# A change to a kernel

A Trainium2 kernel in raw Bass. Each change is traced through the code before it is run; then its result is given, and at the end why.

## The inputs

From the reference program:

~~~python
D_MODEL = 1024
BATCH = 1
SEQ = 512
DEPTH = 2
HEAD_DIM = 64
N_HEADS = 16
D_MIX = N_HEADS * HEAD_DIM
N_HEADS_A = 8
N_KV_A = 2
WINDOW = 128
N_HEADS_B = 4
MOBA_BLOCK = 256
MOBA_TOPK = 3
N_HEADS_C = 4
C_KV_LATENT = 128
N_IDX_HEADS = 4
IDX_DIM = 64
DSA_TOPK = 256
D_FF = 2816
N_BUCKETS = 32
MAX_DISTANCE = 128
RMS_EPS = 1e-6
Q_BLOCK = 128
A_Q = N_HEADS_A * HEAD_DIM
A_KV = N_KV_A * HEAD_DIM
B_QKV = N_HEADS_B * HEAD_DIM
C_Q = N_HEADS_C * HEAD_DIM
C_QIDX = N_IDX_HEADS * IDX_DIM
COL_SIZES = (A_Q, A_KV, A_KV, B_QKV, B_QKV, B_QKV, C_Q, C_KV_LATENT, C_QIDX, IDX_DIM, N_IDX_HEADS)
D_IN = A_Q + 2 * A_KV + 3 * B_QKV + C_Q + C_KV_LATENT + C_QIDX + IDX_DIM + N_IDX_HEADS
N_A_LAYERS = DEPTH // 2
N_B_LAYERS = DEPTH - N_A_LAYERS
A_HEADS = 8
A_HEAD_DIM = D_MODEL // A_HEADS // 2
B_HEADS = 16
B_HEAD_DIM = D_MODEL // B_HEADS
CONV_WIDTH = 3
SUBLN_EPS = 1e-5
NEG_INF = -1e30
_drawn_inputs = setup_inputs
def setup_inputs(seed=0):
    out = dict(first_inputs(seed))
    for name, value in second_inputs(seed + 1).items():
        if name != "x":
            out[name + "_2"] = value
    return out
def setup_inputs(seed=0):
    import zlib
    import numpy as np
    out = dict(_drawn_inputs(seed))
    spreads = {}
    factors = {'a_lam_q1_2': 3.794, 'a_lam_k1_2': 3.22, 'b_f_2': 25.896, 'b_norm_pre_2': 6.304}
    for name, (base, spread) in spreads.items():
        noise = np.random.default_rng([zlib.crc32(name.encode()), seed]).standard_normal(out[name].shape)
        drawn = base * np.exp(spread * noise) if base else spread * noise
        out[name] = __import__('jax').numpy.asarray(drawn.astype(out[name].dtype))
    for name, factor in factors.items():
        out[name] = (out[name] * factor).astype(out[name].dtype)
    return out
~~~

## The kernel

This version passes the check below. Parts that the changes do not touch are left out, as marked.

~~~python
import math
from contextlib import ExitStack
import numpy as np
import concourse.bass as bass
from concourse import mybir
T, D, F, P = 512, 1024, 2816, 128
DEPTH, HD = 2, 64
KT, NT = D // P, T // P
FB = F // P
HALVES = 2
FH = FB // HALVES
BUCKETS, MAX_DIST, WINDOW = 32, 128, 128
D_IN, D_KVF = 2244, 2064
HA, HB, HC, HI = 8, 4, 4, 4
# ... lines 15 to 20 left out
SPAN = T + P
# ... lines 22 to 38 left out
def t5_onehot(window):
# ... lines 40 to 44 left out
    hot = np.zeros((BUCKETS + 1, SPAN), np.float32)
    hot[bucket, np.arange(SPAN)] = 1.0 / SCALE
    hot[BUCKETS] = np.where((dist < 0) | (dist >= window), MASKED / SCALE, 0.0)
    return hot
def program(nc, A, out, stages):
# ... lines 50 to 64 left out
    MIX = {n: i for i, n in enumerate(n for n in stages if n[:3] == "mix")}
    N_HEADS = {"mix_0": 16, "mix_1": 16, "diff": 8, "fox": 16}
# ... lines 67 to 79 left out
    CHAINED = ("diff", "conv_0", "fox", "conv_1")
# ... lines 81 to 110 left out
    for n in stages:
        if n in N_HEADS:
            JOB[n], HEAD[n], OUTB[n], VT_FIRST[n] = jobs, heads, KT * len(OUTB), turned
            jobs, heads, turned = jobs + 16, heads + N_HEADS[n], turned + (4 if n in MIX else KT)
    PL_FIRST = {n: 16 * i for i, n in enumerate(n for n in stages if n[:3] in ("mix", "fox"))}
    FF = {n: FB * i for i, n in enumerate(n for n in stages if n[:3] in ("ffn", "con"))}
    CV = {n: FB * i for i, n in enumerate(n for n in stages if n[:4] == "conv")}
    ctx = ExitStack()
    with ctx:
# ... lines 120 to 128 left out
        def sem(name):
            return ctx.enter_context(nc.semaphore(name))
        xres = put("xres", [P, KT, T])
        h_hi, h_lo = (put(n, [P, KT, T], dt=f32r) for n in ("h_hi", "h_lo"))
# ... lines 133 to 143 left out
        act_hi = put("act_hi", [P, FH, T], big_at, f32r)
        act_lo = put("act_lo", [P, FH, T], big_at + 4 * FH * T, f32r)
# ... lines 146 to 185 left out
        ssq, rms, rstd = put("ssq", [P, T]), put("rms", [P, T]), put("rstd", [P, T])
        ident, ones = put("ident", [P, P]), put("ones", [P, P])
# ... lines 188 to 192 left out
        brow = [put(f"brow{i}", [16, SPAN], bias_at + 4 * SPAN * (2 + i)) for i in range(3)]
# ... lines 194 to 212 left out
        bank = [ctx.enter_context(nc.psum_tensor(f"bank{i}", [P, T], f32)) for i in range(8)]
# ... lines 214 to 217 left out
        STATB, OUT = bank[2], bank[7]
# ... lines 219 to 226 left out
        mm_done = sem("mm_done")
# ... lines 228 to 232 left out
        tab_mm, tab_row, tab_dram, tab_back = sem("tab_mm"), sem("tab_row"), sem("tab_dram"), sem("tab_back")
# ... lines 234 to 236 left out
        tok_step, tok_spread = sem("tok_step"), sem("tok_spread")
        sum_ready, rms_ready, rstd_ready = sem("sum_ready"), sem("rms_ready"), sem("rstd_ready")
        t_ready, hhi_ready, h_ready = sem("t_ready"), sem("hhi_ready"), sem("h_ready")
# ... lines 240 to 244 left out
        acthi_ready, act_ready = sem("acthi_ready"), sem("act_ready")
# ... lines 246 to 267 left out
        def softmax_job(stage, n):
            if stage.startswith("mix"):
                if n < HA:
                    h, lo = n, HD * (n % 2)
# ... lines 272 to 274 left out
                if n < HA + HB:
                    h = n - HA
                    lo = HD * (h % 2)
# ... lines 278 to 280 left out
                lo = HD * (h % 2)
                return dict(q=proj[lo:lo + HD, QC + h // 2, :], k=k_sp[lo:lo + HD, :], window=False, sparse=h,
                            bias=lambda i, h=h: (bias_far[:, HB + h, T - P:T] if i == 0 else
                                                 pen_bias[h % 2][:, off(i):off(i + 1)]))
            if stage == "diff":
                h, lo = n // 2, HD * (n % 2)
                return dict(q=proj[lo:lo + HD, h, :], k=proj[lo:lo + HD, KT + h, :], window=False,
                            bias=lambda i, h=h: bias_diff[:, h, T - P * (i + 1):T])
            lo = HD * (n % 2)
            return dict(q=proj[lo:lo + HD, 2 * KT + n // 2, :], k=proj[lo:lo + HD, n // 2, :], window=False, decay=n,
                        bias=lambda i: causal[:, T - P * (i + 1):T])
        def keys(job, i):
            first = P * max(0, i - 1) if job["window"] else 0
            return first, P * (i + 1) - first
# ... lines 295 to 325 left out
        TABLES = [(table, onehot[1], HA), (table, onehot[0], 16), (table2, onehot[0], 8)]
        out_units = {n: BASE[n] + len(UNITS[kind(n)]) - KT for n in stages}
        BEFORE = {b: a for a, b in NEXT.items()} | {stages[0]: None}
# ... lines 329 to 331 left out
        SQUARES = {n: acc for n in CHAINED}
        CONV_FF = {n: sum(FB for m in stages[:i] if kind(m) == "conv") for i, n in enumerate(stages)}
        def wait_x(eng, stage, k):
            if stage is None:
                eng.wait_ge(bank_free[k % 2], k // 2 + 1)
            elif stage in X_FIRST:
                eng.wait_ge(x_done, X_FIRST[stage] + k + 1)
# ... lines 339 to 346 stand in the diff
            def load(c, src, j=None):
                nk, cols = UNIT[c]
                if c >= 2:
                    sp.wait_ge(lo_ready, c - 1 if j is None else c - 1 + 2 * j)
                elif j is not None:
# ... lines 352 to 355 left out
            def ff(name, up_a, up_b, down):
                for hf in range(HALVES):
                    c = BASE[name] + 30 * hf
                    first = hf * FH * P
                    with sp.Fori(1 if c == 0 else 0, FH) as j:
                        for s, w in enumerate((up_a, up_b)):
                            load(c + s, w[:, :, DS(first + P * j, P)], j)
                    c += 2 * FH
                    with sp.Fori(0, KT // 2) as j:
                        for s in range(2):
                            load(c + s, down[:, hf * FH:(hf + 1) * FH, DS(2 * P * j + P * s, P)], j)
# ... lines 367 to 398 left out
            for name in stages:
# ... lines 400 to 404 left out
                elif kind(name) == "mix":
# ... lines 406 to 410 left out
                elif kind(name) == "diff":
                    columns(c, kview(A["a_w_qkv_2"], 0), 3 * KT)
                    columns(c + 3 * KT, kview(A["a_w_o_2"], 0), KT)
                elif kind(name) == "fox":
# ... lines 415 to 419 left out
                elif kind(name) == "conv":
# ... lines 421 to 427 left out
        def _(pool):
# ... lines 429 to 436 left out
            chain(nc.gpsimd.memset(ones[:, :], 1.0))
# ... lines 438 to 454 left out
            def store_bias_rows():
                for r, (_, _, heads) in enumerate(TABLES):
                    pool.wait_ge(tab_row, 2 * r + 2)
                    pool.dma_start(brow_one[r].ap(), brow[r][heads - 8:heads, :]).then_inc(tab_one, 16)
# ... lines 459 to 465 stand in the diff
                src = bass.AP(brow_d[r].ap().tensor, T - 1 - (width - P), [[SPAN - 1, P], [P * SPAN, 8], [1, width]])
                pool.dma_start(dst, src).then_inc(tab_back, 16)
            def normalise(stage, v):
# ... lines 469 to 488 left out
            for name in stages:
                if name in POOL_SUM:
                    sum_squares(lambda k: wait_x(pool, before, k), xres)
                if name in MIX:
                    if MIX[name] == 0:
                        pool.wait_ge(tab_dram, 16 * 8 * len(TABLES))
# ... lines 495 to 511 left out
                if name == "diff":
                    pool.wait_ge(tab_dram, 16 * 8 * len(TABLES))
# ... lines 514 to 547 left out
        def _(act):
            def hi(c, j=0, also=None):
                if c >= len(UNIT):
                    return
                nk, cols = UNIT[c]
                if also is not None:
                    act.wait_ge(*also)
                if c >= 2:
                    act.wait_ge(mm_done, c - 1 + 2 * j)
                act.wait_ge(raw_full[c % 2], 16 * (c // 2 + 1) + 16 * j)
                nc.scalar.activation(w_hi[c % 2][:, 0:nk, 0:cols], raw[c % 2][:, 0:nk, 0:cols],
                                     ACT.Copy).then_inc(hi_ready, 1)
            def root(name, n):
                nc.scalar.activation(spare[:, :], eps_c[:, :], ACT.Sqrt)
                if ROOT[name]:
                    act.wait_ge(rstd_ready, ROOT[name])
                act.wait_ge(sum_ready, STAT[name] + 1)
                nc.scalar.activation(rms[:, :], STATB[:, :], ACT.Sqrt, bias=eps_c[:, 0:1],
                                     scale=1.0 / n).then_inc(rms_ready, 1)
            def h_high(name, k):
# ... lines 568 to 570 left out
                if name in USED:
                    if k < KT - 1:
                        act.wait_ge(h_used, USED[name] + k + 1)
                    else:
                        act.wait_ge(mm_done, LAST_USE[name] + 1)
                nc.scalar.activation(h_hi[:, k, :], xres[:, k, :], ACT.Copy, scale=gain(g, l, k)).then_inc(hhi_ready, 1)
# ... lines 577 to 594 left out
            def half_root(event, n, half):
                if half == 0:
                    act.wait_ge(rstd_ready, ROOT[event])
                    act.wait_ge(sum_first, HALF_ROOT[event] + 1)
                else:
                    act.wait_ge(sum_ready, STAT[event] + 1)
                nc.scalar.activation(rms[:, HALF[half]], STAT_HALF[half], ACT.Sqrt, bias=eps_c[:, 0:1],
                                     scale=1.0 / n).then_inc(rms_ready if half else rms_first, 1)
            def finish(name):
# ... lines 604 to 607 left out
                hi(c)
                half_root("post_" + name, D, 0)
                half_square(name, 1, 0)
                hi(c + 1)
# ... lines 612 to 623 left out
            def squared_input(name):
                for k in range(KT):
                    h_high(name, k)
                    nc.scalar.activation(SQUARES[name][:, k, :], xres[:, k, :], ACT.Square).then_inc(sq_ready, 1)
            def act_high(jj):
                nc.scalar.activation(act_hi[:, DS(jj, 1), :], prod[:, :].rearrange("p (o n) -> p o n", o=1),
                                     ACT.Copy).then_inc(acthi_ready, 1)
            def down_parts(c, name, halves=False):
                with act.Fori(0, KT // 2 - 1) as j:
                    hi(c + 2, j)
                    hi(c + 3, j)
                if halves:
                    return
                hi(c + KT)
# ... lines 638 to 641 left out
                hi(c + KT + 1)
                if follow:
                    h_high(follow, KT - 1)
            def gated_ff(name):
                for hf in range(HALVES):
                    c = BASE[name] + 30 * hf
                    def pair(j):
# ... lines 649 to 654 left out
                        else:
                            hi(at + 2, jj)
                            hi(at + 3, jj, also=product)
# ... lines 658 to 668 stand in the diff
                def tap(dst, src, ch):
                    nc.scalar.activation(dst[:, :], src[:, :], ACT.Identity, bias=conv[:, l, 3, DS(ch, 1)],
                                         scale=conv[:, l, 2, DS(ch, 1)]).then_inc(tap_ready, 1)
                for hf in range(HALVES):
                    c = BASE[name] + 30 * hf
                    cv = CV[name] + FH * hf
                    lead = 2 if hf == 0 else 1
                    def pair(j, first=False):
                        at, jj = (c + 2 * j, 0) if isinstance(j, int) else (c + 2 * lead, j - lead)
                        if not first:
# ... lines 679 to 684 left out
                        else:
                            hi(at + 2, jj, also=made_g)
                        if not first:
                            act_high(j - 1)
                        tap(tap_g, scaled_g, hf * FH + j)
                        if early and first:
                            hi(at + 4)
                        if early:
                            act.wait_ge(*made_v)
                        else:
                            hi(at + 3, jj, also=made_v)
                        tap(tap_v, scaled_v, FB + hf * FH + j)
                        act.wait_ge(conv_done, 2 * cv + 1 + 2 * j)
                        nc.scalar.activation(gated[:, :], tap_g[:, :], ACT.Gelu_apprx_tanh).then_inc(gelu_ready, 1)
                        if early and first:
                            hi(at + 5)
                    for j in range(lead):
                        pair(j, first=(j == 0))
                    with act.Fori(lead, FH - 1) as j:
                        pair(j)
                    pair(FH - 1)
                    act.wait_ge(prod_ready, cv + FH)
                    act_high(FH - 1)
                    down_parts(c + 2 * FH, None, halves=hf == 1)
# ... lines 709 to 748 left out
            def head_out(stage, v):
# ... lines 750 to 754 left out
                elif v % 2:
                    act.wait_ge(pv_done, g + 1)
                    nc.scalar.activation(h_hi[:, v // 2, :], OUT[:, :], ACT.Copy).then_inc(ohi_ready, 1)
# ... lines 758 to 764 left out
            def sub_high(v):
                act.wait_ge(sub_norm, v + 1)
                nc.scalar.activation(h_hi[:, v, :], proj[:, 2 * KT + v, :], ACT.Copy).then_inc(ohi_ready, 1)
# ... lines 768 to 793 left out
                        exps(stage, v + 3)
                    if v + 1 < n:
                        probs_out(stage, v + 1)
                    head_out(stage, v)
# ... lines 798 to 810 stand in the diff
                    ins = nc.scalar.activation(tok_sq[:, t, :], xtok[:, t, :], ACT.Square, accum_out=tok_sum[:, t:t + 1])
                ins.then_inc(tok_step, 1)
                nc.scalar.activation(spare[:, :], eps_c[:, :], ACT.Sqrt)
                act.wait_ge(tok_step, 1)
                nc.scalar.activation(tok_sum[:, :], tok_sum[:, :], ACT.Sqrt, bias=eps_c[:, 0:1],
                                     scale=1.0 / D).then_inc(rms_ready, 1)
            def token_spread():
                act.wait_ge(sum_ready, 1)
                nc.scalar.activation(rstd[:, :], STATB[:, :], ACT.Copy).then_inc(rstd_ready, 1)
            def channel_rows():
                act.wait_ge(rows_turned, 1 + 2 * DEPTH)
                nc.scalar.activation(g_few[:, :], bank[7][:, FEW_AT:FEW_AT + DEPTH + 1], ACT.Copy).then_inc(rows_out, 1)
                for i in range(2 * DEPTH):
                    nc.scalar.activation(conv[:, i // 2, 2 * (i % 2):2 * (i % 2) + 2, :],
                                         bank[7][:, 4 * FB * i:4 * FB * (i + 1)].rearrange("p (c j) -> p c j", c=2),
                                         ACT.Copy).then_inc(rows_out, 1)
# ... lines 827 to 833 stand in the diff
            for name in stages:
                c = BASE[name]
                if name in CHAINED and name not in HALVED:
                    squared_input(name)
# ... lines 838 to 840 left out
                if name == stages[0]:
                    token_root()
                hi(c + 2)
                if name in SQUARED:
                    hi(c + 3)
                if name == stages[0]:
                    token_spread()
                elif name in HALVED:
# ... lines 849 to 851 left out
                if name not in SQUARED:
                    hi(c + 3)
                if kind(name) == "ffn":
                    gated_ff(name)
                elif kind(name) == "mix":
                    l = MIX[name]
                    for i, cb in enumerate(W_IN_ORDER):
                        if i >= 2:
                            hi(c + i + 2)
# ... lines 861 to 888 left out
                elif kind(name) == "diff":
# ... lines 890 to 926 left out
        def _(dve):
# ... lines 928 to 934 left out
            def lo(c, j=0):
                if c >= len(UNIT):
                    return
                nk, cols = UNIT[c]
                dve.wait_ge(hi_ready, c + 1 + 2 * j)
                nc.vector.tensor_tensor(w_lo[c % 2][:, 0:nk, 0:cols], raw[c % 2][:, 0:nk, 0:cols],
                                        w_hi[c % 2][:, 0:nk, 0:cols].bitcast(f32), ALU.subtract).then_inc(lo_ready, 1)
            def invert(name):
                dve.wait_ge(rms_ready, ROOT[name] + 1)
                dst = rstd if name in BASE else rstd2
                nc.vector.reciprocal(dst[:, :], rms[:, :]).then_inc(rstd_ready, 1)
                dve.wait_ge(rstd_ready, ROOT[name] + 1)
            def h_low(name, k):
                g, l = PRE_GAIN[name]
                dve.wait_ge(hhi_ready, KT * PRE[name] + k + 1)
                nc.vector.scalar_tensor_tensor(h_lo[:, k, :], xres[:, k, :], gain(g, l, k), h_hi[:, k, :].bitcast(f32),
                                               ALU.mult, ALU.subtract).then_inc(h_ready, 1)
            def half_low(name, k, half):
# ... lines 953 to 958 left out
                nc.vector.scalar_tensor_tensor(h_lo[:, k, tok], xres[:, k, tok], gain(g, l, k), h_hi[:, k, tok].bitcast(f32),
                                               ALU.mult, ALU.subtract).then_inc(h_ready if half else h_first, 1)
            def half_take(name, how, half, b):
# ... lines 962 to 966 left out
                else:
                    dve.wait_ge(mm_done, c + 1)
# ... lines 969 to 974 left out
            def half_invert(event, half):
                dst = (rstd if event in BASE else rstd2)[:, HALF[half]]
                if half == 0:
                    dve.wait_ge(rms_first, HALF_ROOT[event] + 1)
                    nc.vector.reciprocal(dst, rms[:, HALF[0]]).then_inc(rstd_first, 1)
                    dve.wait_ge(rstd_first, HALF_ROOT[event] + 1)
                else:
                    dve.wait_ge(rms_ready, ROOT[event] + 1)
                    nc.vector.reciprocal(dst, rms[:, HALF[1]]).then_inc(rstd_ready, 1)
                    dve.wait_ge(rstd_ready, ROOT[event] + 1)
# ... lines 985 to 1011 left out
            def divided(c, dst, j=0, rows=slice(0, P)):
                dve.wait_ge(mm_done, c + 1 + 2 * j)
                nc.vector.tensor_tensor(dst, result(c)[rows, :], rstd[rows, :], ALU.mult).then_inc(bank_free[c % 2], 1)
            def act_low(count, jj):
                dve.wait_ge(acthi_ready, count)
                nc.vector.tensor_tensor(act_lo[:, DS(jj, 1), :], prod[:, :].rearrange("p (o n) -> p o n", o=1),
                                        act_hi[:, DS(jj, 1), :].bitcast(f32), ALU.subtract).then_inc(act_ready, 1)
            def output_gemm(c, how, name, halves=False):
                def take(c, n, j=0):
                    b = c % 2
                    got = bank[b][:, :].rearrange("p (o n) -> p o n", o=1)
                    dve.wait_ge(mm_done, c + 1 + 2 * j)
# ... lines 1024 to 1026 left out
                    elif how == "add":
                        ins = nc.vector.tensor_tensor(xres[:, DS(n, 1), :], got, xres[:, DS(n, 1), :], ALU.add)
                    elif how == "set":
# ... lines 1030 to 1033 left out
                with dve.Fori(0, KT // 2 - 1) as j:
                    for s in range(2):
                        take(c + s, 2 * j + s, j)
                        lo(c + 2 + s, j)
# ... lines 1038 to 1041 left out
                lo(c + KT)
# ... lines 1043 to 1048 left out
                lo(c + KT + 1)
            def gated_ff(name):
                for hf in range(HALVES):
                    c = BASE[name] + 30 * hf
                    a0 = FF[name] + FH * hf
                    def pair(j):
                        at, jj = (c + 2 * j, 0) if isinstance(j, int) else (c + 2, j - 1)
                        divided(at, scaled_g[:, :], jj)
                        if at not in FIRST:
                            lo(at + 2, jj)
# ... lines 1059 to 1061 left out
                        dve.wait_ge(mm_done, c + 2 + 2 * j)
                        nc.vector.tensor_tensor(prod[:, :], gate_r[:, :], result(at + 1)[:, :],
                                                ALU.mult).then_inc(bank_free[(c + 1) % 2], 1)
                        if at not in FIRST:
                            lo(at + 3, jj)
# ... lines 1067 to 1077 stand in the diff
                for hf in range(HALVES):
                    c = BASE[name] + 30 * hf
                    a0, cv = FF[name] + FH * hf, CV[name] + FH * hf
                    def taps(dst, src, ch, count):
                        dve.wait_ge(tap_ready, count)
                        nc.vector.scalar_tensor_tensor(dst[:, 1:T], src[:, 0:T - 1], conv[:, l, 1, DS(ch, 1)],
                                                       dst[:, 1:T], ALU.mult, ALU.add).then_inc(conv_step, 1)
                        dve.wait_ge(conv_step, count)
                        nc.vector.scalar_tensor_tensor(dst[:, 2:T], src[:, 0:T - 2], conv[:, l, 0, DS(ch, 1)],
                                                       dst[:, 2:T], ALU.mult, ALU.add).then_inc(conv_done, 1)
                    lead = 2 if hf == 0 else 1
                    def pair(j, first=False):
                        at, jj = (c + 2 * j, 0) if isinstance(j, int) else (c + 2 * lead, j - lead)
                        early = at in FIRST
                        if not first:
                            dve.wait_ge(prod_ready, cv + j)
                        divided(at, scaled_g[:, :], jj)
                        if not early:
                            lo(at + 2, jj)
                        elif not first:
                            lo(at + 3)
                        if not first:
                            act_low(a0 + j, j - 1)
                        taps(tap_g, scaled_g, hf * FH + j, 2 * cv + 1 + 2 * j)
                        if early and first:
                            lo(at + 4)
                        divided(at + 1, scaled_v[:, :], jj)
                        if not early:
                            lo(at + 3, jj)
                        taps(tap_v, scaled_v, FB + hf * FH + j, 2 * cv + 2 + 2 * j)
                        dve.wait_ge(conv_done, 2 * cv + 2 + 2 * j)
                        if not first:
                            dve.wait_ge(act_ready, a0 + j)
                        dve.wait_ge(gelu_ready, cv + 1 + j)
                        nc.vector.tensor_tensor(prod[:, :], gated[:, :], tap_v[:, :], ALU.mult).then_inc(prod_ready, 1)
                    for j in range(lead):
                        pair(j, first=(j == 0))
                    with dve.Fori(lead, FH - 1) as j:
                        pair(j)
                    pair(FH - 1)
                    act_low(a0 + FH, FH - 1)
                    output_gemm(c + 2 * FH, "set" if hf == 0 else "sum", None, halves=hf == 1)
# ... lines 1120 to 1131 left out
            def topk_rounds(name, first, last):
                per = TOPK // 8
                for n in range(first, last):
# ... lines 1135 to 1204 left out
            def head_out(stage, v):
                if stage != "diff" and v % 2:
                    dve.wait_ge(ohi_ready, OUTB[stage] + v // 2 + 1)
                    nc.vector.tensor_tensor(h_lo[:, v // 2, :], OUT[:, :], h_hi[:, v // 2, :].bitcast(f32),
# ... lines 1209 to 1216 left out
            def sub_low(v):
                dve.wait_ge(ohi_ready, OUTB["diff"] + v + 1)
                nc.vector.tensor_tensor(h_lo[:, v, :], proj[:, 2 * KT + v, :], h_hi[:, v, :].bitcast(f32),
# ... lines 1220 to 1254 left out
                    head_out(stage, v)
                    if stage in MIX and v < HA:
                        topk_rounds(stage, EARLY_ROUNDS + LATE * v // HA, EARLY_ROUNDS + LATE * (v + 1) // HA)
# ... lines 1258 to 1274 stand in the diff
                chain(nc.vector.tensor_scalar(nsinks[:, :, :], sinks[:, :, :], -1.0, None, ALU.mult))
                chain(nc.vector.tensor_scalar(g_sub, g_sub, 1.0 - LAMBDA_INIT, None, ALU.mult))
                chain(nc.vector.tensor_tensor(lam_t[:, :, :], lam_in[:, 0:4:2, :], lam_in[:, 1:4:2, :], ALU.mult))
                nc.vector.reduce_sum(lam_e[:, :], lam_t[:, :, :], AX.X).then_inc(lam_ready, 1)
            def make_lambda():
                dve.wait_ge(lam_ready, 2)
                chain(nc.vector.tensor_tensor(nlam[:, :], lam_e[:, 1:2], lam_e[:, 0:1], ALU.subtract))
# ... lines 1282 to 1293 stand in the diff
                    invert(name)
                if name != "final" and name not in SQUARED:
                    lo(c + 3)
                if name == "final":
# ... lines 1298 to 1306 left out
                elif kind(name) == "mix":
                    l = MIX[name]
                    for i, cb in enumerate(W_IN_ORDER):
                        cols = slice(0, UNIT[c + i][1])
                        divided(c + i, proj[cols, cb, :], 0, cols)
                        if i >= 2 and i + 2 not in POOL_LOW:
                            if i + 1 in POOL_LOW:
                                dve.wait_ge(lo_ready, c + i + 2)
                            lo(c + i + 2)
# ... lines 1316 to 1330 left out
                elif kind(name) == "diff":
                    make_lambda()
                    for i in range(3 * KT):
                        divided(c + i, proj[:, i, :])
                        if i >= 2:
                            lo(c + i + 2)
                    attention(name)
                    output_gemm(c + 3 * KT, "set", None, halves=True)
                elif kind(name) == "fox":
                    z, e, u, cq, ck = (t[FG_ROW:FG_ROW + 16, :] for t in fgate)
                    for i in range(1 + 3 * KT):
# ... lines 1342 to 1346 left out
                        if i >= 2:
                            lo(c + i + 2)
# ... lines 1349 to 1380 left out
        def _(pe):
            def gemm(c, x_hi, x_lo, ready, count, j=0, release=False):
                b = c % 2
                nk, cols = UNIT[c]
                pe.wait_ge(lo_ready, c + 1 + 2 * j)
                if c - 2 not in FIRST:
                    pe.wait_ge(bank_free[b], XT_USES + c // 2 + j)
                for k in range(nk):
                    pe.wait_ge(ready, count + k + 1)
                    for n, (w, x) in enumerate(((w_hi, x_hi), (w_hi, x_lo), (w_lo, x_hi))):
                        mm = nc.tensor.matmul(result(c)[0:cols, :], w[b][:, k, 0:cols], x[:, k, :],
                                              start=(k == 0 and n == 0), stop=(k == nk - 1 and n == 2))
                    if release and k < nk - 1:
                        mm.then_inc(h_used, 1)
                mm.then_inc(mm_done, 1)
            def gemm_both(c, count):
# ... lines 1397 to 1399 left out
                for k in range(KT):
                    pe.wait_ge(h_ready, count + k + 1)
                    for s in range(2):
# ... lines 1403 to 1407 left out
                        if k == KT - 1:
                            mm.then_inc(mm_done, 1)
            def gemm_two(c, x_hi, x_lo, ready, count):
                nk = UNIT[c][0]
                for s, blocks in ((0, range(nk - 1)), (1, range(nk // 2)), (0, [nk - 1]), (1, range(nk // 2, nk))):
# ... lines 1413 to 1416 left out
                    for k in blocks:
                        pe.wait_ge(ready, count + k + 1)
# ... lines 1419 to 1421 left out
                    if blocks[-1] == nk - 1:
                        mm.then_inc(mm_done, 1)
            def gemm_halves(name, c, count):
# ... lines 1425 to 1428 left out
                for half, tok in enumerate(HALF):
                    for k in range(KT):
                        if half == 0:
                            pe.wait_ge(h_first, T_FIRST[before] + k + 1)
                        else:
                            pe.wait_ge(h_ready, count + k + 1)
                        for s in range(2):
                            b = (c + s) % 2
                            cols = UNIT[c + s][1]
                            for n, (w, x) in enumerate(((w_hi, h_hi), (w_hi, h_lo), (w_lo, h_hi))):
                                mm = nc.tensor.matmul(result(c + s)[0:cols, tok], w[b][:, k, 0:cols], x[:, k, tok],
                                                      start=(k == 0 and n == 0), stop=(k == KT - 1 and n == 2))
                            if half and k == KT - 1:
                                mm.then_inc(mm_done, 1)
                    half_stat(name, half, [SQUARES[name][:, k, tok] for k in range(KT)])
            def half_stat(event, half, blocks):
# ... lines 1445 to 1447 left out
                if summed:
                    if half == 0:
                        pe.wait_ge(ssq_ready, POOL_SUM[event] + 1)
                    nc.tensor.matmul(STAT_HALF[half], ones[:, :], ssq[:, HALF[half]], start=True, stop=False)
                for k, b in enumerate(blocks):
# ... lines 1453 to 1456 left out
                    mm = nc.tensor.matmul(STAT_HALF[half], ones[:, :], b, start=(k == 0 and not summed),
                                          stop=(k == len(blocks) - 1))
                mm.then_inc(sum_ready if half else sum_first, 1)
            def finish(name, x_hi, x_lo, ready, count):
                c = out_units[name]
                nk = UNIT[c][0]
                if kind(name) in ("conv", "diff"):
                    gemm_two(c, x_hi, x_lo, ready, count)
                    gemm_pairs(c, KT - 2, x_hi, x_lo, ready, count, first=1)
                else:
                    gemm_pairs(c, KT - 2, x_hi, x_lo, ready, count)
                for half, tok in enumerate(HALF):
                    for s in range(2):
# ... lines 1470 to 1474 left out
                        dst = bank[u % 2][:, tok] if half else EARLY_HALF[s][:, tok]
                        for k in range(nk):
                            pe.wait_ge(ready, count + k + 1)
# ... lines 1478 to 1480 left out
                        mm.then_inc(mm_done if half else half_done, 1)
                        if (half, s) == (1, 0):
                            half_stat("post_" + name, 0, [b[:, HALF[0]] for b in sq_last])
                half_stat("post_" + name, 1, [b[:, HALF[1]] for b in sq_last])
            def first_units(name, c, count):
# ... lines 1486 to 1499 stand in the diff
                    gemm(c + 1, h_hi, h_lo, h_ready, count)
            def gemm_pairs(c, n, x_hi, x_lo, ready, count, first=0):
                with pe.Fori(first, n // 2) as j:
                    for s in range(2):
                        gemm(c + 2 * first + s, x_hi, x_lo, ready, count, j - first if first else j)
# ... lines 1505 to 1507 left out
            def stat_of_sums(name):
                stat_free(name)
                pe.wait_ge(ssq_ready, POOL_SUM[name] + 1)
                nc.tensor.matmul(STATB[:, :], ones[:, :], ssq[:, :], start=True, stop=True).then_inc(sum_ready, 1)
            def stat_of_squares(name, blocks):
                stat_free(name)
                for k, b in enumerate(blocks):
                    pe.wait_ge(sq_ready, SQ_FIRST[name] + k + 1)
                    mm = nc.tensor.matmul(STATB[:, :], ones[:, :], b, start=(k == 0), stop=(k == len(blocks) - 1))
                mm.then_inc(sum_ready, 1)
# ... lines 1518 to 1526 left out
            def scores(stage, n):
                job, g = softmax_job(stage, n), JOB[stage] + n
                for i in range(NT):
                    first, w = keys(job, i)
                    if g:
                        pe.wait_ge(s_biased, NT * (g - 1) + i + 1)
                    mm = nc.tensor.matmul(SCORES[i][:, 0:w], job["q"][:, P * i:P * (i + 1)], job["k"][:, first:first + w],
                                          start=True, stop="decay" not in job)
                    if "decay" in job:
                        row, col = 32 * (job["decay"] % 4), job["decay"] // 4
                        mm = nc.tensor.matmul(SCORES[i][:, 0:w], decay_q[row:row + 4, col, P * i:P * (i + 1)],
                                              decay_k[row:row + 4, col, first:first + w], start=False, stop=True,
# ... lines 1539 to 1562 left out
            def values(stage, v):
# ... lines 1564 to 1569 left out
                elif v % 2 == 0 and v:
# ... lines 1571 to 1611 left out
            for k in range(KT):
                if k >= 2:
                    pe.wait_ge(bank_free[k % 2], k // 2)
                for t in range(NT):
                    mm = nc.tensor.transpose(bank[k % 2][:, P * t:P * (t + 1)], xtok[:, t, P * k:P * (k + 1)], ident[:, :])
                mm.then_inc(x_turned, 1)
            pe.wait_ge(gains_in, 16 * len(GAINS))
            nc.tensor.transpose(bank[5][:, 0:P], gain_rows[:, :], ident[:, :]).then_inc(gains_turned, 1)
            def channel_rows():
                pe.wait_ge(rows_in, 16 * N_ROWS)
                pe.wait_ge(rows_out, 1)
                nc.tensor.transpose(bank[7][:, FEW_AT:FEW_AT + DEPTH + 1], few_rows[:, :],
                                    ident[0:DEPTH + 1, 0:DEPTH + 1]).then_inc(rows_turned, 1)
                for i in range(2 * DEPTH):
                    nc.tensor.transpose(bank[7][:, 4 * FB * i:4 * FB * (i + 1)], conv_rows[i][:, :],
# ... lines 1627 to 1636 stand in the diff
                if name == "final":
                    stat_of_sums(name)
                    continue
                h0 = KT * PRE[name]
                if kind(name) in ("ffn", "conv"):
                    for hf in range(HALVES):
                        if hf == 0:
# ... lines 1644 to 1651 stand in the diff
                        first = 0 if hf else 3 if kind(name) == "conv" else 2
# ... lines 1653 to 1658 stand in the diff
                        else:
                            gemm_pairs(c + 30 * hf + 2 * FH, KT, act_hi, act_lo, act_ready, FF[name] + FH * hf)
                elif kind(name) == "mix":
                    l = MIX[name]
                    first_units(name, c, h0)
                    for i in range(2, 8):
                        gemm(c + i, h_hi, h_lo, h_ready, h0)
# ... lines 1666 to 1684 left out
                    stat_of_squares("ckv_" + name, [sq[0][:, :]])
                    gemm_pairs(c + 8, 6, h_hi, h_lo, h_ready, h0)
# ... lines 1687 to 1689 left out
                    gemm_pairs(c + 14, 4, h_hi, h_lo, h_ready, h0)
# ... lines 1691 to 1698 left out
                    gemm_pairs(c + 18, KT - 2, h_hi, h_lo, o_ready, OUTB[name])
                    gemm(c + 16 + KT, h_hi, h_lo, o_ready, OUTB[name])
                    gemm(c + 17 + KT, h_hi, h_lo, o_ready, OUTB[name], release=True)
                elif kind(name) == "diff":
                    first_units(name, c, h0)
                    gemm(c + 2, h_hi, h_lo, h_ready, h0)
                    gemm(c + 3, h_hi, h_lo, h_ready, h0)
                    gemm_pairs(c, 3 * KT, h_hi, h_lo, h_ready, h0, first=2)
# ... lines 1707 to 1710 left out
                    finish(name, h_hi, h_lo, o_ready, OUTB[name])
                elif kind(name) == "fox":
                    first_units(name, c, h0)
                    gemm(c + 2, h_hi, h_lo, h_ready, h0)
# ... lines 1715 to 1724 left out
            for t in range(NT):
                for a in range(2):
                    if t >= 2:
                        pe.wait_ge(y_out, 2 * (t - 2) + a + 1)
                    for k in range(4 * a, 4 * a + 4):
                        if stages[-1] in CHAINED and t < NT // 2:
                            pe.wait_ge(x_first, T_FIRST[stages[-1]] + k + 1)
                        else:
                            wait_x(pe, stages[-1], k)
# ... lines 1734 to 1756 left out
~~~

## The check

Each version is built for the chip and then run in the instruction-level simulator with its race detector on. The run must end, and the outputs must be finite and agree with the reference within bounds. A version can fail by a data race, a semaphore race, a deadlock, NaN or inf, wrong values, a read of memory that it has not written, or a refusal by the build. The simulator fills memory that was never written with NaN and refuses most reads of bytes that still belong to an earlier tile.

## Change 1, to the kernel above

~~~diff
--- before.py
+++ after.py
@@ -339,8 +339,8 @@
             else:
                 wait_evacuated(eng, out_units[stage] + k)
         FEW_AT = 4 * FB * 2 * DEPTH
+        TABLE_OUT = [(bank[(5, 3, 4)[r]][:, 0:T], bank[6][:, P * r:P * (r + 1)]) for r in range(len(TABLES))]
         POOL_LOW = range(10, 18)
-        PACE = 2
         block = ctx.enter_context(nc.Block())
         @block.sync
         def _(sp):
@@ -459,7 +459,7 @@
                 pool.wait_ge(tab_one, 16 * len(TABLES))
                 for r in range(len(TABLES)):
                     for h in range(8):
-                        pool.wait_ge(mm_done, PACE * (8 * r + h + 1))
+                        pool.wait_ge(mm_done, 2 * FH + 2 + 8 * r + h)
                         row = bass.AP(brow_one[r].ap().tensor, h * SPAN, [[0, P], [1, SPAN]])
                         pool.dma_start(brow_d[r].ap()[h], row).then_inc(tab_dram, 16)
             def spread_bias(dst, r, width):
@@ -658,11 +658,11 @@
                         act_high(j)
                     if hf == 0:
                         pair(0)
-                        if name == stages[0]:
-                            channel_rows()
                     with act.Fori(1 - hf, FH - 1) as j:
                         pair(j)
                     pair(FH - 1)
+                    if hf == 0 and name == stages[0]:
+                        channel_rows()
                     down_parts(c + 2 * FH, name if hf else None)
             def conv_ff(name):
                 l = int(name[-1])
@@ -798,13 +798,14 @@
             for k in range(0, KT, 2):
                 act.wait_ge(x_turned, k + 1)
                 nc.scalar.activation(xres[:, k, :], bank[0][:, :], ACT.Copy).then_inc(bank_free[0], 1)
+                if k == 2:
+                    hi(0)
             act.wait_ge(gains_turned, 1)
             nc.scalar.activation(gains[:, :], bank[5][:, 0:P], ACT.Copy).then_inc(rows_out, 1)
             act.wait_ge(rows_out, 1)
-            hi(0)
-            hi(1)
             for k in range(KT):
                 h_high(stages[0], k)
+            hi(1)
             def token_root():
                 act.wait_ge(x_in, 16)
                 for t in range(NT):
@@ -827,7 +828,7 @@
                 for r, (_, _, heads) in enumerate(TABLES):
                     for a, w in ((0, T), (1, P)):
                         act.wait_ge(tab_mm, 2 * r + a + 1)
-                        nc.scalar.activation(brow[r][0:heads, T * a:T * a + w], bank[5 + a][0:heads, 0:w],
+                        nc.scalar.activation(brow[r][0:heads, T * a:T * a + w], TABLE_OUT[r][a][0:heads, :],
                                              ACT.Copy).then_inc(tab_row, 1)
                 act.wait_ge(lam_ready, 1)
                 nc.scalar.activation(lam_e[:, :], lam_e[:, :], ACT.Exp).then_inc(lam_ready, 1)
@@ -1067,11 +1068,11 @@
                         act_low(a0 + 1 + j, j)
                     if hf == 0:
                         pair(0)
-                        if name == stages[0]:
-                            small_values()
                     with dve.Fori(1 - hf, FH - 1) as j:
                         pair(j)
                     pair(FH - 1)
+                    if hf == 0 and name == stages[0]:
+                        small_values()
                     output_gemm(c + 2 * FH, "half", name if hf else None)
             def conv_ff(name):
                 l = int(name[-1])
@@ -1258,17 +1259,17 @@
             for k in range(1, KT, 2):
                 dve.wait_ge(x_turned, k + 1)
                 nc.vector.tensor_copy(xres[:, k, :], bank[1][:, :]).then_inc(bank_free[1], 1)
-            lo(0)
-            lo(1)
+                if k == 3:
+                    lo(0)
             for k in range(KT):
                 h_low(stages[0], k)
+            lo(1)
             def token_diag():
                 dve.wait_ge(rms_ready, 1)
                 chain(nc.vector.reciprocal(tok_sum[:, :], tok_sum[:, :]))
                 for t in range(NT):
                     ins = nc.vector.tensor_scalar(rms[:, P * t:P * (t + 1)], ident[:, :], tok_sum[:, t:t + 1], None, ALU.mult)
                 ins.then_inc(tok_spread, 1)
-                dve.wait_ge(rstd_ready, 1)
             def small_values():
                 dve.wait_ge(rows_out, 2 + 2 * DEPTH)
                 dve.wait_ge(small_in, 16 * N_SMALL)
@@ -1282,12 +1283,14 @@
                 chain(nc.vector.tensor_scalar(nlam[:, :], nlam[:, :], -LAMBDA_INIT, None, ALU.add))
             for name in stages:
                 c = BASE[name]
+                if name == stages[0]:
+                    token_diag()
                 if name != "final":
                     lo(c + 2)
                     if name in SQUARED:
                         lo(c + 3)
                 if name == stages[0]:
-                    token_diag()
+                    dve.wait_ge(rstd_ready, 1)
                 elif name in HALVED:
                     half_invert(name, 1)
                 else:
@@ -1486,14 +1489,15 @@
                 if name in SQUARED:
                     if name in HALVED:
                         gemm_halves(name, c, count)
+                    elif name == stages[0]:
+                        gemm(c, h_hi, h_lo, h_ready, count)
+                        gemm(c + 1, h_hi, h_lo, h_ready, count)
+                        pe.wait_ge(tok_spread, 1)
+                        nc.tensor.matmul(STATB[:, :], ones[:, :], rms[:, :],
+                                         start=True, stop=True).then_inc(sum_ready, 1)
                     else:
                         gemm_both(c, count)
-                        if name == stages[0]:
-                            pe.wait_ge(tok_spread, 1)
-                            nc.tensor.matmul(STATB[:, :], ones[:, :], rms[:, :],
-                                             start=True, stop=True).then_inc(sum_ready, 1)
-                        else:
-                            stat_of_squares(name, [SQUARES[name][:, k, :] for k in range(KT)])
+                        stat_of_squares(name, [SQUARES[name][:, k, :] for k in range(KT)])
                 else:
                     gemm(c, h_hi, h_lo, h_ready, count)
                     stat_of_sums(name)
@@ -1627,10 +1631,8 @@
                                         ident[0:4 * FB, 0:4 * FB]).then_inc(rows_turned, 1)
                 pe.wait_ge(small_in, 16 * N_SMALL)
                 for r, (tab, hot, heads) in enumerate(TABLES):
-                    if r:
-                        pe.wait_ge(tab_row, 2 * r)
                     for a, w in ((0, T), (1, P)):
-                        nc.tensor.matmul(bank[5 + a][0:heads, 0:w], tab[:, 0:heads], hot[:, T * a:T * a + w],
+                        nc.tensor.matmul(TABLE_OUT[r][a][0:heads, :], tab[:, 0:heads], hot[:, T * a:T * a + w],
                                          start=True, stop=True).then_inc(tab_mm, 1)
             for name in stages:
                 c = BASE[name]
@@ -1644,8 +1646,6 @@
                             first_units(name, c, h0)
                             gemm(c + 2, h_hi, h_lo, h_ready, h0)
                             gemm(c + 3, h_hi, h_lo, h_ready, h0)
-                            if name == stages[0]:
-                                channel_rows()
                             if kind(name) == "conv":
                                 gemm(c + 4, h_hi, h_lo, h_ready, h0)
                                 gemm(c + 5, h_hi, h_lo, h_ready, h0)
@@ -1653,6 +1653,11 @@
                         gemm_pairs(c + 30 * hf, 2 * FH, h_hi, h_lo, h_ready, h0, first=first)
                         if hf and name in CHAINED:
                             finish(name, act_hi, act_lo, act_ready, FF[name] + FH * hf)
+                        elif name == stages[0] and hf == 0:
+                            gemm(c + 2 * FH, act_hi, act_lo, act_ready, FF[name])
+                            channel_rows()
+                            gemm(c + 2 * FH + 1, act_hi, act_lo, act_ready, FF[name])
+                            gemm_pairs(c + 2 * FH, KT, act_hi, act_lo, act_ready, FF[name], first=1)
                         elif kind(name) == "conv":
                             gemm_two(c + 2 * FH, act_hi, act_lo, act_ready, FF[name] + FH * hf)
                             gemm_pairs(c + 2 * FH, KT, act_hi, act_lo, act_ready, FF[name] + FH * hf, first=1)
~~~

### Trace

1. Hunks in order.
 - Setup: adds `TABLE_OUT`, which pairs bank 5, 3 or 4 (`[:, 0:T]`) with `bank[6][:, P*r:P*(r+1)]`, and drops `PACE`.
 - Pool: the `mm_done` targets for the `brow_d` writes change.
 - Activation and Vector `gated_ff`: `channel_rows()` and `small_values()` move from after pair 0 to after pair 10 of half 0.
 - Activation start: `hi(0)` goes after the k=2 copy and `hi(1)` after the `h_high` loop.
 - Activation table copy: reads `TABLE_OUT`.
 - Vector start: `lo(0)` goes after k=3 and `lo(1)` after the `h_low` loop. `token_diag` moves before `lo(2)`, and its `rstd_ready` wait moves after `lo(3)`.
 - PE `first_units`: the first stage now uses two `gemm` calls in place of `gemm_both`.
 - PE table matmuls: target `TABLE_OUT`, and the `tab_row` wait is removed.
 - PE `channel_rows`: moves between down units 22 and 23.

2. Can the Pool targets be reached? FH = 22/2 = 11, so the targets are 24 + 8r + h: 24 first, 32 for r=1, h=0, and 47 last. The old last target was 2*24 = 48, so Pool is not held longer at the end. Down units of half 0 run to 30, and half 1 starts at unit 30. The `tab_row` counts that Pool needs are 2, 4 and 6, and Activation makes exactly six. The new targets add no cycle here.

3. Do the early casts lock? Transpose k=2 on PE waits `bank_free[0] >= 1`, which the k=0 copy gives. Activation then copies k=2 and runs `hi(0)`, which needs only `raw_full[0]` at 16, since c < 2 skips `mm_done`. Vector runs `lo(0)` after k=3, needing `hi_ready >= 1`; transpose 3 needs `bank_free[1] >= 1` from k=1. Both then continue to k=4..7. `hi(1)` follows `h_high`, and `lo(1)` waits `hi_ready >= 2` after `h_low`. `h_low` waits `hhi_ready`, which is issued ahead of `hi(1)`. No cycle.

4. PE first units: `gemm(0)` waits `lo_ready >= 1`, its bank count and `h_ready` 1..8. `gemm(1)` waits `lo_ready >= 2`. Each increments `mm_done` once, in the order 1, 2. Then `tok_spread` is awaited.
 Vector's `token_diag` waits `rms_ready >= 1`, which comes from Activation's `token_root`, issued before `hi(2)`. `hi(2)` needs `mm_done >= 1` and `hi(3)` needs 2; both come before PE's `tok_spread` wait. `lo(2)` and `lo(3)` follow, and then `dve.wait_ge(rstd_ready, 1)`, fed by `token_spread` after `sum_ready`. Moving the wait keeps it ahead of the first `divided`, so the `rstd` read stays covered.

5. End of half 0: pair 10 has at=20 and issues casts 22 and 23 (`hi(at + 2, jj)`, `hi(at + 3, ...)`, and the `lo` pair), all before the moved calls. So `gemm(22)` and, after `channel_rows`, `gemm(23)` have weights without needing the moved work. `gemm(22)` also waits `act_ready` up to 11, from `act_low` in pair 10.
 Activation's `channel_rows` waits `rows_turned >= 5` and `tab_mm`, both from PE after `gemm(22)`. Vector's `small_values` waits `rows_out >= 6`: one from gains, one from `g_few`, four from `conv`. It gives `lam_ready` 1, after which Activation goes on. Unit 24's casts come after that, and PE needs them only after `gemm(23)`. No cycle. `gemm_pairs(..., first=1)` starts at unit c+2*FH+2 with j−1 = 0, so no unit is skipped or doubled.

6. Banks 3, 4 and 5 as table targets. Bank 5 held the gains transpose; PE's `pe.wait_ge(rows_out, 1)` follows its copy. Anything early units left in 3 or 4 was consumed by Vector before the `act_ready` 11 that `gemm(22)` waited for; the definition of `result` is left out. The table copies are finished before `hi(24)`, so unit 24 and everything after it on PE is behind them. Shapes agree: `[0:heads, :]` is 512 columns for a=0 and 128 for a=1.

7. Bank 6, all three tables. Is a write to it ordered against Activation's read of it? The PE sequence, with `tab_mm` after each:
 - r=0: bank 5 (1), bank 6 columns 0:128 (2)
 - r=1: bank 3 (3), bank 6 columns 128:256 (4)
 - r=2: bank 4 (5), bank 6 columns 256:384 (6)

 Activation waits `tab_mm >= 2*r + a + 1`. With count 2 it may read `bank[6][0:16, 0:128]` for r=0. PE meanwhile has no wait between any of these matmuls, because `if r: pe.wait_ge(tab_row, 2 * r)` is gone. So matmul 4 or 6 may write bank 6 while that read runs, and matmul 6 may write it during the r=1 read at count 4.

8. Do disjoint columns close it? The bytes differ: 128 fp32 columns are 512 bytes, so the slots lie at 0, 512 and 1024 of the one 2048-byte bank. The Trainium skill's PSUM page says a TensorE write and a ScalarE access to one bank × 32-partition quadrant at the same time raise `PSUM_COLLISION`, disjoint columns included, and that guarding goes by bank × quadrant, not by address. The rows are 0:8 or 0:16, all in quadrant 0. The old wait on `tab_row` 2r made PE wait for both earlier copies, the bank 6 one included.

9. Could other waits close it? Activation's earlier `g_few` and `conv` copies read bank 7 and only delay it; PE does not wait for them inside the table loop. The only PE waits there precede the loop: `rows_in`, `rows_out >= 1`, `small_in`. Matmul 6 has no edge from the bank 6 read of r=0 or r=1. The bank 7 transposes are different: `act.wait_ge(rows_turned, 1 + 2 * DEPTH)` lets all five finish before the first read.

10. Other moved reads: `conv_rows`, `few_rows` and the one-hot tables are now read after `act_hi` is filled. Their addresses are in left-out lines, so overlap cannot be judged.

11. Weighing: the start-up and the pacing show no cycle in the printed lines, and the values would be right if the accesses happened not to meet. The standing fault is unordered PE writes and Activation reads in bank 6, quadrant 0, left when the `tab_row` wait was removed. The forecast is a PSUM bank conflict reported as a race; the remaining doubt is whether the detector works by bank or by bytes.

Verdict before the run: it fails with a data race (chance of passing: 27 in 100).

### Result

The version failed with a data race.

~~~text
PsumBankConflict: PSUM bank conflict (core 0): Activation READ(bank6) and the earlier PE WRITE(bank6) both use PSUM bank 6, partitions 0-31, and nothing orders them: the earlier instruction is PE instruction #606 and engine Activation is only synchronized with PE instructions through #602.
Prior Instruction I-10030 :  PE Matmult out=[dt.float32@bank6_set+256:[[512, 8], [1, 128]]] in=[dt.float32@onehot0_127_set+512:[[640, 33], [1, 128]], dt.float32@table2_130_set:[[8, 33], [1, 8]]] start_tensor_calc=True stop_tensor_calc=True tile_size=(64, 32) tile_position=(0, 0)  update:S[tab_mm]++1
Current Instruction I-2049 : ACT Activation wait:S[tab_mm]>=2 out=[dt.float32@brow0_131_set+512:[[640, 8], [1, 128]]] in=[dt.float32@bank6_set:[[512, 8], [1, 128]], 0, 1, 0] func=ActivationFunctionType.Copy  update:S[tab_row]++1
~~~

## Trying a fix

Step 7 found this fault: PE #606 (I-10030) is matmul 6, writing bank6+256 for r=2; Activation's I-2049 is the r=0 read at tab_mm>=2, synchronized through #602. Waiting tab_row 2*r before each later bank 6 matmul restores the order and leaves banks 3 and 4 unheld.

~~~diff
--- before.py
+++ after.py
@@ -1633,4 +1633,6 @@
                 for r, (tab, hot, heads) in enumerate(TABLES):
                     for a, w in ((0, T), (1, P)):
+                        if r and a:
+                            pe.wait_ge(tab_row, 2 * r)
                         nc.tensor.matmul(TABLE_OUT[r][a][0:heads, :], tab[:, 0:heads], hot[:, T * a:T * a + w],
                                          start=True, stop=True).then_inc(tab_mm, 1)
~~~

Matmul 4 waits tab_row 2 and matmul 6 waits tab_row 4, so every earlier bank 6 copy is finished. Those copies need only tab_mm 2 and 4, already given, so no cycle arises. The wide outputs use three separate banks. The remaining risk is a fault hidden behind this one, in left-out bank uses or in the tiles at bias_at and big_at; PE had already issued all six matmuls without another report. Chance of passing: 86 in 100.

The patched version passed the check.

The pass confirms that the added waits order the bank 6 writes behind the copies; the patched version was not run on a chip. It cures the fault, giving up PE's run ahead of the copies from matmul 4 on. "Leaves banks 3 and 4 unheld" is false for bank 4: matmul 5 follows matmul 4's wait on PE. Activation could instead wait for `tab_mm` 6 before its first bank 6 copy.

## Why change 1 failed

The deciding rule, from the PSUM page of the Trainium skill, is to guard by bank × quadrant, not by address. Before the change, the `tab_row` wait held PE until both copies of the earlier table were done.

A chip can be harmed: that page says a TensorE write meeting a ScalarE read there raises `PSUM_COLLISION` and the reader mostly gets wrong data. Whether the two accesses would meet in time on a chip is not run.

The trace in hindsight. Steps 7 to 9 decided it: the shared bank, the removed `tab_row` wait and the quadrant rule.

Step 7 is false in "bank[6][0:16, 0:128]" for r=0: `TABLES` gives that table `HA` = 8 heads. Step 2 is false in "Down units of half 0 run to 30": they are units 22 to 29, since 22 + 8 = 30 is the first of half 1.

Step 6 rested on the left-out `result`, and step 10 left open addresses not printed. The result settles the doubt whether the checker goes by bank or bytes. The patched version's pass meets the start-up, pacing and moved-read doubts in the simulator only.

To carry over. When matmul outputs are moved into separate columns of one PSUM bank and a wait between writer and reader is dropped, check that each read is still ordered, before or after, against every write to that bank and quadrant, not only its own columns.
